# A change to a kernel

A Trainium2 kernel in raw Bass. Each change is traced through the code before it is run; then its result is given, and at the end why.

## The inputs

From the reference program:

~~~python
D_MODEL = 1024
BATCH = 1
SEQ = 512
DEPTH = 1
CHUNK = 64
D_MIX = D_MODEL
D_A = D_MIX // 2
D_B = D_MIX - D_A
H_A = 8
DH_A = D_A // H_A
H_B = 8
DH_B = D_B // H_B
SGU_BLOCK = 128
Q_BLOCK = 128
D_FF = 2816
N_SUB = 3
OFF_Z_A = 0
OFF_Q = 2 * D_A
OFF_K = OFF_Q + D_B
OFF_V = OFF_K + D_B
OFF_F = OFF_V + D_B
N_IN = OFF_F + H_B
EPS = 1e-6
NEG_INF = -1e30
_first_inputs = first_inputs
_narrow_inputs = first_inputs
D_MIX_2 = D_MODEL
D_RWKV = D_MIX_2 // 2
D_CONV = D_MIX_2 - D_RWKV
HEAD_SIZE = 64
N_HEADS = D_RWKV // HEAD_SIZE
LORA_W = 64
LORA_A = 64
LORA_G = 128
CONV_WIDTH = 31
D_SHIFT = 3 * D_RWKV + LORA_W + LORA_A + LORA_G
D_IN = D_SHIFT + 2 * D_CONV
RMS_EPS = 1e-6
GN_EPS = 64e-5
LN_EPS = 1e-5
DECAY_SCALE = math.exp(-0.5)
_first_inputs_2 = second_inputs
_narrow_inputs_2 = second_inputs
DEPTH_3 = 2
ROPE_THETA = 10000.0
A_HEADS = D_MODEL // 128
A_HEAD_DIM = 64
D_A_3 = A_HEADS * A_HEAD_DIM
IDX_HEADS = 8
IDX_DIM = 32
TOPK_MAX = 256
B_HEADS = D_MODEL // 256
def setup_inputs(seed=0):
    out = dict(first_inputs(seed))
    for name, value in second_inputs(seed + 1).items():
        if name != "x":
            out[name + "_2"] = value
    for name, value in third_inputs(seed + 2).items():
        if name != "x":
            out[name + "_3"] = value
    return out
def setup_inputs(seed=0):
    import zlib
    import numpy as np
    out = dict(_drawn_inputs(seed))
    spreads = {}
    factors = {'ffn1_norm_post_2': 2.754,
     'g_mix_3': 8.0,
     'lam_q1_3': 8.0,
     'lam_k1_3': 8.0,
     'lam_q2_3': 8.0,
     'lam_k2_3': 8.0,
     'g_subln_3': 25.296,
     'g_ffn_3': 8.0,
     'g_final_3': 8.881}
    for name, (base, spread) in spreads.items():
        noise = np.random.default_rng([zlib.crc32(name.encode()), seed]).standard_normal(out[name].shape)
        drawn = base * np.exp(spread * noise) if base else spread * noise
        out[name] = jnp.asarray(drawn.astype(out[name].dtype))
    for name, factor in factors.items():
        out[name] = (out[name] * factor).astype(out[name].dtype)
    return out
~~~

## The kernel

This version passes the check below. Parts that the changes do not touch are left out, as marked.

~~~python
from contextlib import ExitStack
import numpy as np
import concourse.bass as bass
from concourse import mybir
F32 = mybir.dt.float32
F32R = mybir.dt.float32r
BF16 = mybir.dt.bfloat16
ACT = mybir.ActivationFunctionType
ALU = mybir.AluOpType
AX = mybir.AxisListType.X
P = 128
S = 512
D = 1024
KD = D // P
# ... lines 15 to 23 left out
ADA_FIRST = KD
ADA_WEIGHED = (4, 5, 6)
# ... lines 26 to 77 left out
def build_program(nc, T, plan):
# ... lines 79 to 82 left out
    with ctx:
# ... lines 84 to 98 left out
        PV = sb("PV", [P, T["pv"].shape[1]])
# ... lines 100 to 132 left out
        for s_, sub_ in enumerate(plan["subs"]):
# ... lines 134 to 149 left out
        first_loaded = [sem(f"first_loaded{n}") for n in range(ADA_FIRST)]
# ... lines 151 to 153 left out
        ada_used, cv_read, cv_ready, sc_ready = sem("ada_used"), sem("cv_read"), sem("cv_ready"), sem("sc_ready")
        params = sem("params")
# ... lines 156 to 166 left out
        def ada_raw(a):
            n = a % ADA_SLOTS
            return (G if ADA_FIRST > a >= ADA_SLOTS else E)[:, 4 * n:4 * n + 4, :].rearrange("p a b -> p (a b)")
        def ada_unit(a):
            return ada_raw(a).rearrange("p (o k c) -> p o k c", o=2, c=P)
        def ada_arrives(eng, a, i=0):
            if a < ADA_FIRST:
                eng.wait_ge(first_loaded[a], 16)
            else:
                n = a - ADA_FIRST
# ... lines 177 to 186 left out
        for s_, sub_ in enumerate(SUBS_):
# ... lines 188 to 237 left out
        def turn_plan(pairs, beside):
# ... lines 239 to 244 left out
            last = {n: max(x for x, y in enumerate(turns) if y[1] == n) for n in range(len(pairs))}
# ... lines 246 to 248 left out
        def pe_attention(pe, t, pairs, before_scores=lambda n: None, before_turns=lambda: None, beside={}, add=None,
# ... lines 250 to 256 left out
            def additions(pair, x, i):
                added = pair["added"](x, i)
                for a, (left, right, c0) in enumerate(added):
# ... lines 260 to 307 left out
            def attend(n):
# ... lines 309 to 316 left out
                for a, b in enumerate((0, 1, 3, 2)):
# ... lines 318 to 448 left out
        def pe_token_unit(pe, t, h, w, u, banks, free=lambda i: None, order=range(NT)):
            h["unit_arrives"](w + u)
            wh, wl = (x.rearrange("p (k c) -> p k c", k=4) for x in PLACE[w + u])
            for n, i in enumerate(order):
# ... lines 453 to 463 left out
        def act_token_blocks(act, t, used, evacuate, order=range(NT)):
            tokens = t.add("tokens", TOKEN_BLOCKS) - TOKEN_BLOCKS
            for n, i in enumerate(order):
# ... lines 467 to 553 left out
        def act_mix1(act, t, sub, h):
# ... lines 555 to 605 left out
            def between(n):
                if n == -1:
                    h["rsqrt"](4, bank=PM[BANK_O])
# ... lines 609 to 614 left out
            h["rsqrt"](4, bank=PM[1])
            h["high"](Y, order=K_ORDER["mix1"], part=(4, 5, 6, 7))
        def dve_mix1(dve, t, sub, h):
# ... lines 618 to 658 left out
            split(w + 11)
            for m in range(4):
                dve.wait_ge(sgu_done, m + 1)
                ya = YA1[:, m, :].rearrange("p (n i) -> p n i", n=NT)
                bias = SGB[:, m * P:(m + 1) * P].unsqueeze(1).to_broadcast([P, NT, P])
                chain(nc.vector.tensor_tensor(ya, PM[(13 + m) % 8][:].rearrange("p (n i) -> p n i", n=NT), bias, ALU.add))
                nc.vector.tensor_tensor(YA1[:, m, :], YA1[:, m, :], U1[:, m, :], ALU.mult).then_inc(ya_ready, 1)
            t.add("w", 11)
            t.add("proj", 21)
            dve.wait_ge(ya_ready, 4)
            lo = h["low"](Y, order=K_ORDER["mix1"])
            def gated(n):
                if n == 3:
                    split(w + 12)
                if n in (1, 2):
                    for m in (2 * n - 2, 2 * n - 1):
                        nc.vector.scalar_tensor_tensor(Y[:, m, :], YA1[:, m, :], col("gnorm_a", m), R[:], ALU.mult, ALU.mult)\
                            .then_inc(t_ready, 1)
                if n == 4:
                    lo(2)
                    lo(3)
            dve_attention(dve, t, pairs_fox(), chain, between=gated, weighed=lambda n: n == 0 and h["rsqrt"](4, bank=PM[BANK_O]))
            lo(0)
            lo(1)
            h["rsqrt"](4, bank=PM[1])
            for m in range(4):
                nc.vector.scalar_tensor_tensor(Y[:, 4 + m, :], YB1[:, m, :], col("gnorm_b", m), R[:], ALU.mult, ALU.mult)\
                    .then_inc(t_ready, 1)
                if m >= 1:
                    lo(3 + m)
            lo(7)
        kinds_ = [sub_["kind"] for sub_ in plan["subs"]]
        QA3, KA3, VA3 = E[:, 0:4, :], E[:, 4:8, :], E[:, 8:12, :]
        QB3, KB3, VB3 = A[:, 0:4, :], A[:, 4:8, :], A[:, 12:16, :]
        PB3 = [[x[:, 0:3, :].rearrange("p a s -> p (a s)") for x in (E[:, 12:16, :], A[:, 16:19, :])], two_halves(G[:, 0:5, :])]
        IQ3, IK3, OB3 = A[:, 16:18, :], A[:, 18, :], G[:, 12:16, :]
        SC3 = A[:, 19:22, :].rearrange("p a s -> p (a s)")
        SC_AT = {1: 0, 2: 256, 3: 640}
        ROPE = {64: (G[:, 16, :], G[:, 17, :]), 32: (G[:, 18, :], G[:, 19, :])}
        TURN3 = [G[:, 20, :], G[:, 21, :], R0[:]]
        SIN3 = [V[:], R[:]]
        MK3 = G[:, 22:24, :].rearrange("p a s -> p (a s)").bitcast(BF16)
        W3 = sb("W3", [P, NT, 8])
        M8 = sb("M8", [P, 8])
        GLU_LAST = sb("GLU_LAST", [P, S + 30])
        LAM = sb("LAM", [P, 8])
        IW3 = A[0:8, 19, :]
        SWAP = [(i + 16) % 32 for i in range(32)]
        m3_loads, swapped, roped = (sem(n) for n in ("m3_loads", "swapped", "roped"))
        iw_turned, iw_taken = sem("iw_turned"), sem("iw_taken")
        sub_y, sub_root, sub_spread = sem("sub_y"), sem("sub_root"), sem("sub_spread")
        cos_done, sin_done = sem("cos_done"), sem("sin_done")
        sub_squared, sub_summed, sub_read, sub_r0 = (sem(n) for n in ("sub_squared", "sub_summed", "sub_read", "sub_r0"))
        dots_done, dots_read, weighed, keys_taken = (sem(n) for n in ("dots_done", "dots_read", "weighed", "keys_taken"))
        lam_in, lam_sum, lam_exp = sem("lam_in"), sem("lam_sum"), sem("lam_exp")
        TOPK = 128
        MARK = -3.0e38
        LAM_INIT = [0.8 - 0.6 * float(np.exp(-0.3 * layer)) for layer in range(2)]
        N_PROJ3 = 28
        ROPED = [(0, 0, 32, IK3)] + [(1, c, 32, IQ3[:, c, :]) for c in range(2)]
        for first_unit, x_ in ((2, QA3), (8, QB3), (4, KA3), (10, KB3)):
            for m_ in range(4):
                ROPED.append((first_unit + m_ // 2, m_ % 2, 64, x_[:, m_, :]))
# ... lines 722 to 729 stand in the diff
        TOKENS3 = {6: (VA3, 0), 7: (VA3, 1), 12: (VB3, 0), 13: (VB3, 1)}
        def turns_of(u):
            return [(n, r) for n, r in enumerate(ROPED) if r[0] == u]
        AUX3 = [("lambda", 0), ("weights", 0)]
        for u_ in range(1, U3):
            for c_ in (0, 1):
                AUX3 += [("dots", d) for d in DOTS_AFTER.get((u_, c_), [])]
        BANK3 = {key: 6 + n % 2 for n, key in enumerate(AUX3)}
        PROJ3, n_ = {}, 0
        for u_ in range(U3):
            k_ = {0: 2, 6: 0, 7: 4, 12: 0, 13: 4}.get(u_, 2)
            PROJ3[u_] = list(range(n_, n_ + k_))
            n_ += k_
        assert n_ == N_PROJ3
        def pair_diff(hd):
            return dict(two=False, q=lambda i: QB3[:, hd, i * P:(i + 1) * P], k=lambda w: KB3[:, hd, 0:w],
                        added=lambda x, i: [(IDB[:], MKB[:], i * P)], scale=0.125, v=lambda x, k: VB3[:, k, hd * P:(hd + 1) * P],
                        dest=OB3[:, hd, :], minus=LAM[:, 7:8], p=PB3, floor=FLOOR[:, :, hd])
        def pair_dsa(m):
            return dict(two=True, q=lambda i: QA3[:, m, i * P:(i + 1) * P], k=lambda w: KA3[:, m, 0:w],
                        added=lambda x, i: [(IDB[:], MK3[:, SC_AT[i]:SC_AT[i] + (i + 1) * P] if i else MKB[:], 0)],
                        scale=0.125, v=lambda x, k: VA3[:, k, (2 * m + x) * 64:(2 * m + x + 1) * 64],
                        dest=Y[:, m, :], minus=None, p=PB3)
        PAIRS3 = [pair_diff(hd) for hd in range(4)] + [pair_dsa(m) for m in range(4)]
        SUB_AT = {6: (0,)}
        def bank3(j):
            return j % 6 if j < 24 else 4 + (j - 24 + 2) % 4
        pool_t = Tally()
        def pool_mix3(pool, name):
            w0, hl0 = starts[name]
            pool.wait_ge(hl_done, hl0)
            pool.wait_ge(w_used, w0)
            for to, n in zip(ROPE[64] + ROPE[32], ("cos64", "sin64", "cos32", "sin32")):
                pool.dma_start(to, T[n]).then_inc(m3_loads, 16)
            n = pool_t.add("m3")
            pool.wait_ge(m3_loads, 64 * n)
            for n, (_, c, size, to) in enumerate(ROPED):
                x, n_all = TURN3[n % 3], pool_t.add("turns")
                pool.wait_ge(swapped, n_all)
                pool.tensor_tensor(x, x, ROPE[size][0], ALU.mult).then_inc(cos_done, 1)
                pool.wait_ge(cos_done, n_all)
                pool.wait_ge(sin_done, n_all)
                pool.tensor_tensor(to, x, SIN3[n % 2], ALU.add).then_inc(roped, 1)
                pool.wait_ge(roped, n_all)
        def pe_mix3(pe, t, sub, h):
            w, proj0, turns0, dots0 = t("w"), t("proj"), t("turns"), t("dots")
            def bank(j):
                if bank3(j) >= 6:
                    pe.wait_ge(dots_read, dots0 + len(DOTS))
                elif j >= 6:
                    pe.wait_ge(proj_evac, proj0 + (j - 5 if j < 24 else bank3(j) + 19))
                return PM[bank3(j)]
            def aux(key):
                n = AUX3.index(key)
                if n >= 2:
                    kind, before = AUX3[n - 2]
                    if kind == "dots":
                        pe.wait_ge(dots_read, dots0 + DOTS.index(before) + 1)
                    elif kind == "weights":
                        pe.wait_ge(iw_taken, t("iw"))
                    else:
                        pe.wait_ge(lam_exp, t("lam"))
                return PM[BANK3[key]]
            def dot(d):
                i, hd = d
                if d == DOTS[0]:
# ... lines 796 to 799 left out
            def between(u):
                def after(c):
# ... lines 802 to 808 left out
                    for d in DOTS_AFTER.get((u, c), []):
# ... lines 810 to 825 left out
            t.add("dots", len(DOTS))
# ... lines 827 to 870 left out
        def act_mix3(act, t, sub, h):
            w, split, turns0, dots0 = t("w"), h["split"], t("turns"), t("dots")
            def read_dots(u, c):
                for i, hd in DOTS_AFTER.get((u, c), []):
                    n = dots0 + DOTS.index((i, hd)) + 1
# ... lines 876 to 883 left out
            for u in range(U3 - 1):
# ... lines 885 to 893 left out
                for c, j in enumerate(PROJ3[u]):
# ... lines 895 to 912 left out
            t.add("dots", len(DOTS))
# ... lines 914 to 952 left out
        def dve_mix3(dve, t, sub, h):
# ... lines 954 to 970 left out
            def weigh(i, hd):
                n = dots0 + DOTS.index((i, hd)) + 1
# ... lines 973 to 990 left out
            for u in range(U3 - 1):
                for n, r in turns_of(u - 1):
                    rope(n, r)
                for c in (0, 1):
                    for d in DOTS_AFTER.get((u, c), []):
# ... lines 996 to 1006 left out
            t.add("dots", len(DOTS))
# ... lines 1008 to 1139 left out
        step_at = {e: {k: n + 1 for n, k in enumerate(x)} for e, x in (("pe", pe_steps), ("act", act_steps), ("dve", dve_steps))}
# ... lines 1141 to 1234 left out
        def pe_pairs(pe, raise_, after):
            mm = nc.tensor.matmul
            def products(m, a):
# ... lines 1238 to 1246 left out
                for b in range(2):
                    for n in range(NT):
                        for c, to in enumerate(CHUNK_ROWS):
                            tk = slice(n * P + c * CH, n * P + (c + 1) * CH)
                            for par, ro in enumerate(CHUNK_ROWS):
# ... lines 1252 to 1293 left out
            def read_queries(m):
# ... lines 1295 to 1299 left out
                for n in range(NT):
                    for par, to in enumerate(CHUNK_ROWS):
                        for c, rows in enumerate(CHUNK_ROWS):
                            last = mm(tile(fill(c)[to, :], n), tz(par, n, 0, rows), au(m, par, 2, n, rows), start=True, stop=True)
                raise_(last, "r", m)
            def local_values(m):
                for n in range(NT):
                    for part in range(2):
                        for par, to in enumerate(CHUNK_ROWS):
                            for c, rows in enumerate(CHUNK_ROWS):
# ... lines 1310 to 1312 left out
            def merges(m):
                after("act", "yl", m)
                for n in range(NT):
                    for x in range(3):
                        for par, to in enumerate(CHUNK_ROWS):
                            for c, rows in enumerate(CHUNK_ROWS):
# ... lines 1319 to 1434 left out
        def act_mix2(act, t, sub, h):
# ... lines 1436 to 1504 left out
            def merges(m):
                after("pe", "mg", m)
                for c, dest in enumerate((B2, KK2)):
# ... lines 1508 to 1789 left out
        def pool_gains(pool, s):
# ... lines 1791 to 1794 left out
            for c, to in enumerate(GAINS[s]):
                pool.dma_start(to, T["row_" + name][:, S * c:S * c + S]).then_inc(gains_loaded, 16)
        def pool_mixers(pool):
            for s, sub in enumerate(plan["subs"]):
# ... lines 1799 to 1810 left out
        for s_, sub_ in enumerate(plan["subs"]):
# ... lines 1812 to 1818 left out
        def _(sp):
            sp.dma_start(PV[:], T["pv"]).then_inc(params, 16)
            sp.dma_start(ONES[:], T["ones"]).then_inc(params, 16)
            if plan["ada"]:
                for a in range(ADA_FIRST):
# ... lines 1824 to 1846 left out
        def _(pool):
            if plan["ada"]:
# ... lines 1849 to 1853 left out
                with pool.Fori(0, (ADA - ADA_FIRST) // ADA_SLOTS) as i:
                    for a in range(ADA_FIRST, ADA_FIRST + ADA_SLOTS):
# ... lines 1856 to 1860 left out
        def _(pe):
# ... lines 1862 to 1903 left out
            def ada(a, i=0, bank=ADA_BANK, base=0):
                raw = ada_unit(a)
                for c in range(2):
                    out = bank[:, bass.ds(2 * a + c - base + 2 * i, 1)]
                    if a < ADA_FIRST and c == 0:
# ... lines 1909 to 1912 left out
                    else:
                        if a < ADA_FIRST or c == 0:
# ... lines 1915 to 1933 left out
            def part(src, w, i, tokens, begins, ends):
                wh, wl = (x.rearrange("p (k c) -> p k c", k=2) for x in PLACE[w])
                for c in range(2):
                    for n, (xh, xl) in enumerate(src):
# ... lines 1938 to 1960 left out
            def enter(s):
# ... lines 1962 to 1964 left out
                for half in range(2):
                    cols_ = slice(256 * half, 256 * half + 256)
                    for n, banks in enumerate(units):
# ... lines 1968 to 1990 left out
            def ffn(sub, s):
                w, base = t("w"), t("act_ready")
                with_ada = plan["ada"] and s == 0
                def gate_up(u, i=0):
# ... lines 1995 to 1998 left out
                    if with_ada and u in (2, 3):
                        for a in range(2):
                            ada(ADA_FIRST + 2 * (u - 2) + a, bank=PS[2])
                    elif with_ada and u >= 4:
                        ada(ADA_FIRST + u, i)
# ... lines 2004 to 2024 left out
                    pe.wait_ge(ah_done, t("ah") + u + 1 + i)
                    pe.wait_ge(al_done, t("ah") + u + 1 + i)
                def down(u, i=0):
                    arrives(u, i)
                    for x in (0, 2, 3, 1) if with_ada and u == 0 else range(NT):
                        if u == 0 and x == 0 and s in MADE:
                            gains_arrive(pe, s)
                        if u == 0 and x >= 2:
                            pe.wait_ge(act_ready, t("act_ready") - 3 + x)
                        if u == 0 and x == 1 and with_ada:
                            for a in range(ADA - ADA_SLOTS - 2, ADA - ADA_SLOTS):
                                ada(a)
                            pe.wait_ge(cv_read, 3)
                        last = part(acts(u), w + u, x, slice(x * P, (x + 1) * P), u == 0, False)
                    last.then_inc(w_used, 1)
                down(0)
                down(1)
                with pe.Fori(0, DOWN - 5, 2) as i:
                    down(2, i)
                    down(3, i)
                down(DOWN - 3)
                arrives(DOWN - 2)
                leave(s, w + DOWN - 2, acts(DOWN - 2), acts(DOWN - 1), lambda: arrives(DOWN - 1))
                t.add("w", DOWN)
                t.add("ah", DOWN)
            def out_projection(s, order, tokens, freed):
                w = t("w")
                hl0 = t.add("hl", KD) - KD
                def acts(u):
                    return [(HH[:, k, :], HL[:, k, :]) for k in order[2 * u:2 * u + 2]]
                def arrives(u):
                    unit_arrives(w + u)
                    pe.wait_ge(hl_done, hl0 + 2 * u + 2)
                for u in range(2):
                    arrives(u)
                    for i in tokens if u == 0 else range(NT):
                        if u == 0:
                            freed(i)
                        last = part(acts(u), w + u, i, slice(i * P, (i + 1) * P), u == 0, False)
                    last.then_inc(w_used, 1)
                arrives(2)
                leave(s, w + 2, acts(2), acts(3), lambda: arrives(3))
                t.add("w", 4)
            def ada_columns(a):
                raw, out = ada_unit(a), ADA_BANK[:, 2 * a:2 * a + 1]
                ada_arrives(pe, a)
                for k in range(KD):
                    nc.tensor.matmul(out, raw[:, 0, k, :], PV[:, cols["silu_c"] + k:cols["silu_c"] + k + 1],
                                     start=k == 0, stop=k == KD - 1)
            def ada_summed_columns(a):
                pe.wait_ge(ada_summed, a + 1)
                for c in (0, 1) if a in ADA_WEIGHED else (1,):
                    last = nc.tensor.matmul(ADA_BANK[:, 2 * a + c:2 * a + c + 1], ada_unit(a)[:, c, 0, :], ONES[:, 0:1],
                                            start=True, stop=True)
                last.then_inc(ada_used, 1)
            pe.wait_ge(params, N_PARAMS)
            if plan["ada"]:
                for _ in range(16):
                    nc.tensor.matmul(PS[7][:, 0:P], ONES[:], ONES[:], start=True, stop=True)
                pe.wait_ge(sc_ready, 1)
                ada_columns(0)
                ada_columns(1)
                ada_summed_columns(0)
# ... lines 2088 to 2096 stand in the diff
                    pe.wait_ge(cv_read, 1)
                else:
                    t.add("layer")
                    enter(s)
                if sub["kind"] == "ffn":
                    ffn(sub, s)
                else:
                    tokens, freed = pe_mixers[sub["kind"]](pe, t, sub, dict(mm3=mm3, blocks=blocks, unit_arrives=unit_arrives,
                                                                            project=project, norm=norm))
                    out_projection(s, K_ORDER[sub["kind"]], tokens, freed)
                t.add("out", 2 * NT - 1)
        @block.scalar
        def _(act):
            t = Tally()
            chain = Chain(act, sem("act_chain"))
            def split(w, i=0):
                if w >= n_w:
                    return
                act.wait_ge(raw_loaded[w % 2], 16 * (w // 2 + 1) + 8 * i)
                if BEFORE[w] is not None:
                    act.wait_ge(w_used, BEFORE[w] + 1 + i)
                nc.scalar.activation(PLACE[w][0], RAW[:, w % 2, :], ACT.Copy).then_inc(w_hi, 1)
            def rsqrt(n=KD, bank=None):
                e = t.add("norms")
                act.wait_ge(stat_done, e)
                if e > 1:
                    act.wait_ge(r_done, e - 1)
                nc.scalar.activation(R0[:], (PS[4 + e % 2] if bank is None else bank)[:], ACT.Ln, bias=EPS_COL, scale=1.0 / (n * P)).then_inc(ln_done, 1)
                act.wait_ge(ln_done, e)
                nc.scalar.activation(R0[:], R0[:], ACT.Exp, scale=-0.5).then_inc(r0_done, 1)
            def norm_in(order, following=lambda: None):
                if t("norms"):
                    act.wait_ge(stat_done, t("norms"))
                for j, m in enumerate(order):
                    if t("x"):
                        act.wait_ge(x_done, t("x") - KD + j + 1)
                    nc.scalar.activation(SQ[:, m, :], X[:, m, :], ACT.Square).then_inc(sq_done, 1)
                following()
                rsqrt()
            def gains(s):
                for c, to in enumerate(GAINS[s]):
                    act.wait_ge(gains_made, 2 * MADE.index(s) + c + 1)
                    src = (PS[1 + c] if plan["subs"][s]["kind"] == "mix1" else PS[c])
                    nc.scalar.activation(to, src[:], ACT.Copy).then_inc(gains_ready, 1)
            def boundary(s, sub):
                post, onward = sub["post"], s + 1 < len(plan["subs"])
                last_w = t("w")
                def square_out(i):
                    if i:
                        act.wait_ge(sqh_done, t("sqh") + 2 * i)
                    for c in range(2):
                        out_wait(act, t, 2 * i + c)
                        nc.scalar.activation(JUNK[0][:, c * S:(c + 1) * S], PS[2 * i + c][:], ACT.Square,
                                             accum_out=stat(i, c)).then_inc(sqh_done, 1)
                def root_out(i):
                    act.wait_ge(sqh_done, t("sqh") + 2 * i + 2)
                    chain(nc.scalar.activation(stat(i, 2), stat(i, 1), ACT.Identity, bias=EPS_COL, scale=1.0 / D))
                    chain(nc.scalar.activation(stat(i, 3), stat(i, 0), ACT.Ln, bias=stat(i, 2), scale=1.0 / D))
                    nc.scalar.activation(stat(i, 3), stat(i, 3), ACT.Exp, scale=-0.5).then_inc(root_begun, 1)
                def square_in(i):
                    act.wait_ge(x_done, t("x") + i + 1)
                    nc.scalar.activation(JUNK[1], XT[:, i, :], ACT.Square, accum_out=stat(i, 8)).then_inc(sqx_done, 1)
                    act.wait_ge(sqx_done, t("sqx") + i + 1)
# ... lines 2160 to 2208 left out
                        hi(n)
                t.add("x", NT)
                t.add("sqx", NT)
                t.add("sqh", 2 * NT if post else 0)
                t.add("turned", NT if onward else 0)
                t.add("hl", 2 * KD if onward else 0)
            def high(src, shift=None, given=0, ready=lambda m: None, order=range(KD), part=range(KD)):
                if part[0] == 0:
                    t.add("t", KD - given)
                for m in (order[x] for x in part):
                    ready(m)
                    if m >= given:
                        act.wait_ge(t_ready, t("t") - KD + m + 1)
                    if shift:
                        ins = nc.scalar.activation(HH[:, m, :], src[:, m, :], ACT.Identity, bias=col(shift, m))
                    else:
                        ins = nc.scalar.activation(HH[:, m, :], src[:, m, :], ACT.Copy)
                    ins.then_inc(hh_done, 1)
            def ffn(sub, s):
                w, base = t("w"), t("act_ready")
                def silu(u, i=0):
                    act.wait_ge(w_used, w + u + 1 + i)
                    if u >= 2:
                        act.wait_ge(act_ready, base + u - 1 + i)
                    nc.scalar.activation(SG[:, u % 2, :], PS[4 + 2 * (u % 2)][:], ACT.Silu).then_inc(silu_done, 1)
                def high_act(n, i=0):
                    nc.scalar.activation(AH[:, n % 2, :, :], A[:, bass.ds(2 * n + 2 * i, 2), :], ACT.Copy)\
                        .then_inc(ah_done, 1)
                for u in (0, 1):
                    silu(u)
                    split(w + u + 2)
                if s in MADE and s:
                    gains(s)
                with act.Fori(0, KF - 4, 2) as i:
                    for u in (2, 3):
                        silu(u, i)
                        split(w + u + 2, i)
                act.wait_ge(act_ready, base + 4)
                high_act(0)
                high_act(1)
                if s == 0:
                    gains(s)
                for u in (KF - 2, KF - 1):
                    silu(u)
                    split(w + u + 2)
                w = t.add("w", KF)
                t.add("act_ready", KF)
                act.wait_ge(act_ready, t("act_ready"))
                def after_down(u, i=0):
                    act.wait_ge(w_used, w + u + 1 + i)
                    high_act(u + 2, i)
                    split(w + u + 2, i)
                with act.Fori(0, DOWN - 3, 2) as i:
                    after_down(0, i)
                    after_down(1, i)
                after_down(DOWN - 3)
                t.add("w", DOWN)
                act.wait_ge(al_done, t.add("ah", DOWN) - 1)
                split(t("w"))
            act.wait_ge(params, N_PARAMS)
            if plan["ada"]:
                sc = PV[:, cols["silu_c"]:cols["silu_c"] + KD]
                nc.scalar.activation(sc, PV[:, cols["c"]:cols["c"] + KD], ACT.Silu).then_inc(sc_ready, 1)
            nc.scalar.preload_act_table_set("natural_log_exp_and_others")
            act.wait_ge(x_loaded, 16)
            def weigh_ada(a):
                ada_arrives(act, a)
                for k in range(KD):
# ... lines 2277 to 2284 stand in the diff
            high(Y, plan["subs"][0]["shift"])
            t.add("hl", KD)
            for s, sub in enumerate(plan["subs"]):
                if sub["kind"] == "ffn":
                    ffn(sub, s)
                else:
                    act_mixers[sub["kind"]](act, t, sub, dict(split=split, rsqrt=rsqrt, chain=chain, high=high, gains=gains))
                    w = t("w")
                    for u in range(2):
                        act.wait_ge(w_used, w + u + 1)
                        split(w + u + 2)
                    t.add("w", 4)
                    t.add("hl", KD)
                    split(t("w"))
                nc.scalar.preload_act_table_set("natural_log_exp_and_others")
                boundary(s, sub)
                t.add("out", 2 * NT - 1)
        @block.vector
        def _(dve):
            t = Tally()
            chain = Chain(dve, sem("dve_chain"))
            def split(w, i=0):
                if w >= n_w:
                    return
                dve.wait_ge(w_hi, w + 1 + i)
                nc.vector.tensor_tensor(PLACE[w][1], RAW[:, w % 2, :], PLACE[w][0].bitcast(F32),
                                        ALU.subtract).then_inc(w_lo, 1)
            def rsqrt(n=KD, bank=None):
                e = t.add("norms")
                dve.wait_ge(ln_done, e)
                chain(nc.vector.tensor_scalar(V[:], (PS[4 + e % 2] if bank is None else bank)[:], 1.0 / (n * P), EPS, ALU.mult, ALU.add))
                dve.wait_ge(r0_done, e)
                chain(nc.vector.tensor_tensor(R[:], R0[:], R0[:], ALU.mult))
                chain(nc.vector.scalar_tensor_tensor(R[:], R[:], -0.5, V[:], ALU.mult, ALU.mult))
                nc.vector.scalar_tensor_tensor(R[:], R[:], 1.5, R0[:], ALU.add, ALU.mult).then_inc(r_done, 1)
                dve.wait_ge(r_done, e)
            def low(src, shift=None, order=range(KD)):
                def one(m):
                    dve.wait_ge(hh_done, hh0 + list(order).index(m) + 1)
                    nc.vector.scalar_tensor_tensor(HL[:, m, :], src[:, m, :], col(shift, m) if shift else 0.0,
                                                   HH[:, m, :].bitcast(F32), ALU.add, ALU.subtract)\
                        .then_inc(hl_done, 1)
                hh0 = t.add("hh", KD) - KD
                return one
            def norm_in(gain, shift):
                lo = low(Y, shift)
                for m in range(KD):
                    nc.vector.scalar_tensor_tensor(Y[:, m, :], X[:, m, :], col(gain, m), R[:], ALU.mult, ALU.mult)\
                        .then_inc(t_ready, 1)
                    if m >= 1:
                        lo(m - 1)
                lo(KD - 1)
            def ffn(sub, s):
                w, base = t("w"), t("silu")
                def gated(u, i=0):
                    dve.wait_ge(silu_done, base + u + 1 + i)
                    nc.vector.tensor_tensor(A[:, bass.ds(u + i, 1), :].rearrange("p o s -> p (o s)"),
                                            SG[:, u % 2, :], PS[5 + 2 * (u % 2)][:], ALU.mult)\
                        .then_inc(act_ready, 1)
                def low_act(n, i=0):
                    dve.wait_ge(ah_done, t("ah") + n + 1 + i)
                    nc.vector.tensor_tensor(AL[:, n % 2, :, :], A[:, bass.ds(2 * n + 2 * i, 2), :],
                                            AH[:, n % 2, :, :].bitcast(F32), ALU.subtract).then_inc(al_done, 1)
                with_ada = plan["ada"] and s == 0
                def step(u, i=0):
                    gated(u, i)
                    split(w + u + 2, i)
                    if with_ada and u == KF - 4:
                        dve.wait_ge(ada_used, ADA_FIRST + ADA_SLOTS)
                        modulation(2 * ADA_FIRST, 3 * KD)
                        nc.vector.memset(stat(0, 15), 0.0).then_inc(cv_ready, 1)
                    if with_ada:
                        for a in (2 * u, 2 * u + 1) if u < 2 else (u + 2,):
                            ada_sums(ADA_FIRST + a, i)
# ... lines 2359 to 2377 left out
                if with_ada:
                    for u in range(DOWN - 3):
                        after_down(u)
                        if u < ADA_SLOTS:
                            ada_sums(ADA - ADA_SLOTS + u)
# ... lines 2383 to 2467 left out
                    normed(3)
                else:
                    leaves = gained if post else add_out
                    leaves(2)
                    for n in range(KD):
                        lo(n)
                    if last_w + 1 not in ASIDE:
                        split(last_w + 1)
                    leaves(3)
                    if not post:
                        normed(2)
                    else:
                        add_out(2)
                        add_out(3)
                        normed(2)
                    normed(3)
                    for n in range(KD, 2 * KD):
                        lo(n)
                    t.add("hh", 2 * KD)
                    t.add("turned", NT)
                t.add("x", NT)
                t.add("sqx", NT)
                t.add("hg", 2 * NT)
                t.add("sqh", 2 * NT if post else 0)
            def ada_sums(a, i=0):
                raw = ada_unit(a)
                silu_c = PV[:, cols["silu_c"]:cols["silu_c"] + KD].unsqueeze(2)
                scaled = 3 * a - len([b for b in ADA_WEIGHED if b < a])
                if a in ADA_WEIGHED:
                    dve.wait_ge(ada_weighted, ADA_WEIGHED.index(a) + 1)
                    for n, half in enumerate((4, 2, 1)):
                        if n:
                            dve.wait_ge(ada_scaled, scaled + n)
                        nc.vector.tensor_tensor(raw[..., 0:half, :], raw[..., 0:half, :], raw[..., half:2 * half, :], ALU.add)\
                            .then_inc(ada_summed if half == 1 else ada_scaled, 1)
                    return
                ada_arrives(dve, a, i)
                if a < ADA_FIRST:
                    x, by = raw[:, 1, :, :], silu_c.to_broadcast([P, KD, P])
                else:
                    x, by = raw, silu_c.unsqueeze(1).to_broadcast([P, 2, KD, P])
                nc.vector.tensor_tensor(x, x, by, ALU.mult).then_inc(ada_scaled, 1)
                for n, half in enumerate((4, 2, 1)):
                    dve.wait_ge(ada_scaled, scaled + n + 1 + 3 * i)
                    nc.vector.tensor_tensor(x[..., 0:half, :], x[..., 0:half, :], x[..., half:2 * half, :], ALU.add)\
                        .then_inc(ada_summed if half == 1 else ada_scaled, 1)
            def modulation(a, b):
                bank = TAIL_BANK[:, 0:b - a] if b > 2 * (ADA - ADA_SLOTS) else (PS[2] if a == 2 * ADA_FIRST else ADA_BANK)[:, a:b]
                nc.vector.tensor_tensor(CV[:, a:b], bank, PV[:, cols["b_ada"] + a:cols["b_ada"] + b], ALU.add)\
                    .then_inc(cv_read, 1)
                dve.wait_ge(cv_read, t.add("cv"))
                for v in range(a // KD, -(-b // KD)):
                    c0, c1 = max(a, v * KD), min(b, (v + 1) * KD)
                    sub, what, m = v // 3, v % 3, c0 - v * KD
                    if what == 0:
                        continue
                    name, factor = ("npre", 1.0) if what == 1 else ("npost", 0.5 if sub != 1 else 1.0)
                    g = PV[:, cols[f"{name}{sub}"] + m:cols[f"{name}{sub}"] + m + c1 - c0]
                    cv = CV[:, c0:c1]
                    chain(nc.vector.scalar_tensor_tensor(cv, cv, 1.0, g, ALU.add, ALU.mult))
                    if factor != 1.0:
                        chain(nc.vector.tensor_scalar(cv, cv, factor, None, ALU.mult))
            dve.wait_ge(params, N_PARAMS)
# ... lines 2531 to 2539 stand in the diff
                modulation(0, 2 * ADA_FIRST)
            norm_in(plan["subs"][0]["pre"], plan["subs"][0]["shift"])
            dve.wait_ge(cn_loaded, 16)
            for to, name in ((IDB, "ident"), (MKC, "causal"), (MKB, "chunked")):
                nc.vector.tensor_copy(to[:], const(name)).then_inc(consts_ready, 1)
            nc.vector.tensor_copy(PICK[:], const("pick", 8)).then_inc(consts_ready, 1)
            split(1)
            for s, sub in enumerate(plan["subs"]):
                if sub["kind"] == "ffn":
                    ffn(sub, s)
                else:
                    dve_mixers[sub["kind"]](dve, t, sub, dict(split=split, rsqrt=rsqrt, chain=chain, low=low))
                    w = t("w")
                    for u in range(2):
                        split(w + u + 2)
                    t.add("w", 4)
                    split(t("w"))
                boundary(s, sub)
                t.add("out", 2 * NT - 1)
                if plan["ada"] and s == 0:
                    dve.wait_ge(ada_used, ADA)
                    modulation(2 * (ADA - ADA_SLOTS), VECTORS * KD)
def more_vectors(a, v):
    v["fox_b"] = np.concatenate([a["fox_b_f"][0], np.zeros(P - 8, np.float32)])
    v["gnorm_a"] = a["gnorm_a_g"][0]
    v["gnorm_b"] = a["gnorm_b_g"][0]
    for to, n in (("mu", "shift_mu"), ("w0", "w0"), ("a0", "a0"), ("k_k", "k_k"), ("k_a", "k_a"), ("gn_w", "gn_w"),
                  ("gn_b", "gn_b"), ("conv_b", "conv_b"), ("conv_ln_w", "conv_ln_w"), ("conv_ln_b", "conv_ln_b")):
        v[to] = a[n + "_2"][0]
    v["r_k"] = a["r_k_2"][0].reshape(-1)
    v["conv_dw"] = a["conv_dw_2"][0].reshape(-1)
    none = np.zeros(P - 64, np.float32)
    for i in range(2):
        v[f"g_sub{i}"] = a["g_subln_3"][i]
        v[f"lam{i}"] = np.concatenate([x for n in ("q1", "q2", "k1", "k2") for x in (a[f"lam_{n}_3"][i], none)])
def constants():
    q, k = np.arange(P)[:, None], np.arange(P)[None]
    return {"ident": np.eye(P, dtype=np.float32),
            "pick": np.tile(np.eye(8, 8, dtype=np.float32), (16, 1)) * (np.arange(P) % 32 < 8)[:, None].astype(np.float32),
            "blocks": (q // 64 == k // 64).astype(np.float32),
            "centre": (q == k) - (q // 64 == k // 64).astype(np.float32) / np.float32(64),
            "later": np.concatenate([k[:, :64] > q % 64, k[:, :64] >= q % 64], axis=1).astype(np.float32),
            "causal": np.where(k <= q, 0.0, -BIG).astype(np.float32),
            "chunked": np.where(k // 64 <= q // 64, 0.0, -BIG).astype(np.float32)}
def more_arrays(a, plan):
    def rows(v):
        return np.ascontiguousarray(np.broadcast_to(v, (P, v.size)))
    out = {}
    kinds = [s["kind"] for s in plan["subs"]]
    if "mix1" in kinds:
        out["ln_g"], out["ln_b"] = rows(a["sgu_ln_g"][0]), rows(a["sgu_ln_b"][0])
        out["sgu_w"] = np.ascontiguousarray(a["sgu_w"][0].transpose(2, 0, 1))
        b = a["sgu_b"][0].reshape(4, 2, P)
        out["sgu_b"] = np.ascontiguousarray(np.repeat(b, 64, axis=1).transpose(1, 0, 2).reshape(P, S))
    if "mix2" in kinds:
        out["lora_up"] = np.concatenate([a["w_up_2"][0], a["a_up_2"][0]])
        q, k = np.arange(P)[:, None], np.arange(P)[None]
        q, k = q % 64, k[:, :64]
        out["levels"] = np.concatenate([(q >> l + 1 == k >> l + 1) & (k >> l & 1 == 1) & (q >> l & 1 == 0)
                                        for l in range(6)] + [q == k] + [np.arange(P)[:, None] // 64 == np.arange(32)[None]]
                                       + [-1.0 * (np.arange(P)[:, None] % 32 == np.arange(P)[None] // 64)], axis=1).astype(np.float32)
        out["g_up"] = np.ascontiguousarray(a["g_up_2"][0])
# ... lines 2602 to 2724 left out
~~~

## The check

Each version is built for the chip and then run in the instruction-level simulator with its race detector on. The run must end, and the outputs must be finite and agree with the reference within bounds. A version can fail by a data race, a semaphore race, a deadlock, NaN or inf, wrong values, a read of memory that it has not written, or a refusal by the build. The simulator fills memory that was never written with NaN and refuses most reads of bytes that still belong to an earlier tile.

## Change 1, to the kernel above

~~~diff
--- before.py
+++ after.py
@@ -722,8 +722,8 @@
         ROPED.sort(key=lambda r: (r[0], r[1]))
         ROUNDS = [(i, n) for i in (1, 2, 3) for n in range(TOPK // 8)]
         DOTS = [(i, hd) for i in (1, 2, 3) for hd in range(8)]
-        SLOTS3 = [(3, 1), (4, 0), (4, 1), (5, 0), (5, 1), (6, 0), (7, 0), (8, 0)]
-        DOTS_AFTER = {x: DOTS[3 * n:3 * n + 3] for n, x in enumerate(SLOTS3)}
+        SLOTS3 = [(3, 0), (3, 1), (4, 0), (4, 1), (5, 0), (5, 1), (6, 0), (7, 0), (8, 0), (8, 1), (9, 0), (9, 1)]
+        DOTS_AFTER = {x: DOTS[2 * n:2 * n + 2] for n, x in enumerate(SLOTS3)}
         TAKES = {4: 3, 5: 4, 6: 7, 7: 9, 8: 8, 9: 4, 10: 2, 11: 2, 12: 3, 13: 1}
         TAKES_LATE = {0: 1, 1: 2, 2: 2}
         U3 = 14
@@ -2088,9 +2088,12 @@
                 ada_summed_columns(1)
             norm()
             if plan["ada"]:
-                for a in (2, 3, 7):
-                    ada_columns(a)
-                for a in range(2, ADA_FIRST):
+                ada_columns(2)
+                ada_columns(3)
+                ada_summed_columns(2)
+                ada_summed_columns(3)
+                ada_columns(7)
+                for a in range(4, ADA_FIRST):
                     ada_summed_columns(a)
             for s, sub in enumerate(plan["subs"]):
                 if s == 0:
@@ -2277,8 +2280,8 @@
                     column = PV[:, cols["silu_c"] + k:cols["silu_c"] + k + 1]
                     last = nc.scalar.activation(ada_unit(a)[:, :, k, :], ada_unit(a)[:, :, k, :], ACT.Copy, scale=column)
                 last.then_inc(ada_weighted, 1)
-            norm_in(range(KD))
-            for a in ADA_WEIGHED:
+            norm_in(range(KD), lambda: weigh_ada(ADA_WEIGHED[0]))
+            for a in ADA_WEIGHED[1:]:
                 weigh_ada(a)
             split(0)
             split(1)
@@ -2531,9 +2534,13 @@
             t.add("sq", KD)
             if plan["ada"]:
                 dve.wait_ge(sc_ready, 1)
-                for a in range(ADA_FIRST):
+                for a in range(5):
                     ada_sums(a)
-            rsqrt()
+                rsqrt()
+                for a in range(5, ADA_FIRST):
+                    ada_sums(a)
+            else:
+                rsqrt()
             split(0)
             if plan["ada"]:
                 dve.wait_ge(ada_used, ADA_FIRST)
~~~

### Trace

1. The diff, hunk by hunk.
 - Hunk 1: `SLOTS3` goes from 8 to 12 slots and `DOTS_AFTER` from 3 dots a slot to 2. Through `AUX3`/`BANK3` this touches `PM[6]` and `PM[7]`, and `dots_done`, `dots_read`, `weighed`.
 - Hunk 2: on the tensor engine, `ada_summed_columns(2)` and `(3)` move ahead of `ada_columns(7)`. This touches `ADA_BANK`, `ada_summed`, `ada_used`.
 - Hunk 3: on ScalarE, `weigh_ada(4)` moves into the `following` hook of `norm_in`, ahead of `rsqrt()`. It touches ada unit 4, the silu columns of `PV`, `ada_weighted`.
 - Hunk 4: on VectorE, `rsqrt()` moves from after `ada_sums(7)` to after `ada_sums(4)`. It touches `V`, `R`, `ada_scaled`, `ada_summed`.

2. Hunk 1, the counts. There are 3*8 = 24 dots, and 12 slots of 2 hold them all: (3,0) takes dots 0-1, (4,1) 6-7, (7,0) 14-15, (8,0) 16-17, (9,1) 22-23. `AUX3` walks `u_` from 1 to 13 with c in (0,1), so every slot is included, and banks alternate 6, 7. `bank(j)` waits for `dots0 + len(DOTS)` only for bank3(j) >= 6. The projection indices are u7: 12-15, u8: 16-17, u9: 18-19, u11: 22-23, u13: 24-27. Only j = 24 and 25 use banks 6 and 7, after (9,1). No circular wait follows.

3. Does any top-k round now come before its scores? Rounds 0-15 need dots 0-7, rounds 16-31 need 8-15, rounds 32-47 need 16-23. The cumulative `TAKES` are 3, 7, 14, 23, 31, 35 for u = 4..9. Unit 4 starts round 0, which already needed dot 7 from slot (4,1), so in the passing code the takes of unit 4 had to follow c = 1. Unit 7 takes rounds 14-22, and dots 14-15 arrive at (7,0). Unit 9 takes rounds 31-34, and dots 22-23 arrive at (9,1). The schedule fits if the takes keep their place after the c loop; that line is left out.

4. Do the first dots at (3,0) find their operands? `IK3` comes from unit 0 and `IQ3` from unit 1. VectorE runs `rope` for `turns_of(u - 1)` at the head of unit u, so those turns are issued in units 1 and 2, before unit 3. `IW3` shares row 19 of `A` with `SC3`, and the transposition of the weights stands before all dots in `AUX3`; `aux` for the second dot waits on `iw_taken`. The lines that place the "weights" entry and the body of `dot` are left out, and nothing printed contradicts the order.

5. Hunk 2. `ada_summed_columns(a)` waits for `ada_summed` >= a + 1: 3, then 4, later 5 to 8. VectorE raises it in the order a = 0..7. `ada_used` still gets 8 increments in a order. `ada_columns(7)` is a finished start/stop group on column 14 of `ADA_BANK`; the summed columns of 2 and 3 are separate single matmuls, so no open accumulation group is split. `ada_columns(a)` reads half 0 of its unit, and VectorE scales only `raw[:, 1, :, :]` for unweighed units, so these are disjoint. This closes.

6. Hunk 4 with hunk 3, as a question of deadlock. VectorE's `ada_sums(4)` waits for `ada_weighted` >= 1. ScalarE now raises that before its own `rsqrt`. ScalarE's `rsqrt` waits for `stat_done` from `norm()`, which follows `ada_summed_columns(0)` and `(1)`, and these need only VectorE's sums 0 and 1. VectorE's `rsqrt` waits on `ln_done` and `r0_done`; ScalarE reaches them without needing VectorE's result, since e = 1 skips the `r_done` wait. Then sums 5 and 6 wait for 2 and 3 of `ada_weighted`, raised after ScalarE's `rsqrt`. No cycle exists.

7. Hunk 3, who wrote what `weigh_ada(4)` reads? Its scale is `column = PV[:, cols["silu_c"] + k:...]`. Those columns are written by ScalarE itself: `nc.scalar.activation(sc, ..., ACT.Silu).then_inc(sc_ready, 1)`. The reader is on the same engine, but issue order is not data visibility: the Trainium skill's VectorE page reports that with no semaphore a ScalarE accumulator output used as the next op's `scale` operand is read stale. A wait that covers `sc_ready` = 1 is therefore needed. Intervening instructions are not a wait either; the kernel itself puts `act.wait_ge(ln_done, e)` or `chain` on such same-engine pairs.

8. What ordered that read before the change? The three weighings came after `norm_in` had run `rsqrt()`. That calls `act.wait_ge(stat_done, e)` with e = 1. `stat_done` comes from the tensor engine's `norm()`, and that queue had passed `pe.wait_ge(sc_ready, 1)` first. The chain silu write, `sc_ready`, tensor engine, `stat_done`, ScalarE was complete, and it covered all 24 activations of units 4, 5 and 6.

9. What orders it after the change? ScalarE's waits between the silu write and the first activation of `weigh_ada(4)` are these:
 - `act.wait_ge(x_loaded, 16)`: a load of x, with no printed link to the silu write.
 - In `norm_in`, `if t("norms")` is false at the first call, since `rsqrt` is what adds to it. `if t("x")` is false too, as x is added only in a boundary. The eight Square activations have no wait.
 - In `ada_arrives(act, 4)`, 4 < 8 gives `eng.wait_ge(first_loaded[4], 16)`, a weight load into fresh memory.
 None carries `sc_ready`. The table preload between carries no semaphore. So the eight reads of silu columns 0..7 by unit 4's activations are unordered against the write of the same bytes of `PV`.

10. Could the left-out lines close it? The bodies of `norm_in` and `weigh_ada` are printed whole. Only the issue of the x and `first_loaded` loads is partly unseen, and a load has no need to wait for `sc_ready`. Units 5 and 6 remain behind `rsqrt()` and keep their order, and VectorE's `dve.wait_ge(sc_ready, 1)` covers only its own reads.

11. Weighing. The slot change, the tensor engine order and the new place of VectorE's `rsqrt` show no fault in the printed lines. The moved `weigh_ada(4)` lost the waits in `rsqrt()` that ordered the silu columns before their use as a scale. This is met near the start of the run on every schedule, so a race detector should report a read after write on `PV`. Wrong values would be only a later symptom. The remaining doubt is whether the detector accepts the intervening table load or squares as ordering.

Verdict before the run: it fails with a data race (chance of passing: 13 in 100).

### Result

The version failed with a data race.

~~~text
RaceCondition: Single-core race (core 0)
READ(PV) without proper synchronization with prior op WRITE(PV) which is Activation instruction #1, but this READ is only synchronized with Activation instructions through #0.
Prior Instruction I-15699 : ACT Activation wait:S[params]>=32 out=[dt.float32@PV_set+9:[[390, 128], [1, 8]]] in=[dt.float32@PV_set+1:[[390, 128], [1, 8]], 0, 1, 0] func=ActivationFunctionType.Silu  update:S[sc_ready]++1
Current Instruction I-15711 : ACT Activation wait:S[first_loaded4]>=16 out=[dt.float32@G_set:[[12288, 128], [1024, 2], [1, 128]]] in=[dt.float32@G_set:[[12288, 128], [1024, 2], [1, 128]], 0, dt.float32@PV_set+9:[[390, 128], [1, 1]], 0] func=ActivationFunctionType.Copy 
~~~

## Trying a fix

Steps 7 to 9 found this fault. The write is ScalarE's Silu, I-15699, raising `sc_ready`; the read is I-15711, the first `weigh_ada(4)` activation, with `PV_set+9` as scale and only `first_loaded4` awaited. A ScalarE wait for `sc_ready` at 1 is missing.

~~~diff
--- before.py
+++ after.py
@@ -2276,4 +2276,5 @@
             act.wait_ge(x_loaded, 16)
             def weigh_ada(a):
+                act.wait_ge(sc_ready, 1)
                 ada_arrives(act, a)
                 for k in range(KD):
~~~

The wait stands before every scale read of the silu columns and names the only increment of `sc_ready`, which ScalarE itself issued earlier, so it can neither hang nor count wrongly. Units 5 and 6 merely wait again for a reached value. The remaining risk is a fault that this early race hid, most likely in the new dot slots, where the `dot` body and the place of the weights transposition are left out. That weighs moderately against a pass. Chance of passing: 82 in 100.

The patched version passed the check.

The pass confirms that waiting for `sc_ready` closes the race, with all four hunks kept; no hunk was tested alone, and the patched version was not run on a chip. The patch cures the fault: the reader now waits on the writer's own increment. It gives up no part of the change, though units 5 and 6 repeat a satisfied wait. One wait right after the Silu activation, inside `if plan["ada"]:`, would also serve.

## Why change 1 failed

The rule, from the message: on ScalarE a same-engine read still needs synchronization with the earlier write. Before the change `act.wait_ge(stat_done, e)` in `rsqrt()` likely gave it; `norm()` is left out.

Harm on a chip is unclear: the Trainium skill's VectorE page measured a stale ScalarE accumulator `scale` between consecutive operations, removed by one intervening DVE op. Here a table preload and eight Squares intervene on ScalarE; no run settles that.

The trace in hindsight. The forecast was right. Step 9 decided it, by listing every ScalarE wait between the write and unit 4's weighing and finding that "None carries `sc_ready`". Step 8 rested on the left-out body of `norm()` for "`stat_done` comes from the tensor engine's `norm()`", and steps 3 and 4 left open the place of the takes and the body of `dot`. The result settles the doubt in step 11: the checker does not take the intervening table load or Squares as ordering. The patched version passed with only the added wait, so the other three hunks draw no objection in the simulator as they stand together.

To carry over. When work moves ahead of a wait on the same engine's queue, check whether that wait, directly or through another engine's queue, was what ordered an earlier write of that engine before the moved read of the same bytes. Here the read was a `scale` operand on ScalarE.
